# A change to a kernel

A Trainium2 kernel in raw Bass. Each change is traced through the code before it is run; then its result is given, and at the end why.

## The inputs

From the reference program:

~~~python
D_MODEL = 1024
BATCH = 1
SEQ = 512
DEPTH = 1
GRID_W = 64
CTX_LEN = 256
RET_HEADS = 8
RET_QK_DIM = 64
RET_V_DIM = 128
RET_QK_WIDTH = RET_HEADS * RET_QK_DIM
RET_V_WIDTH = RET_HEADS * RET_V_DIM
CHUNK = 128
ROPE_BASE = 10000.0
FOURIER_GROUPS = 4
FOURIER_GROUP_DIM = 128
FOURIER_WIDTH = FOURIER_GROUPS * FOURIER_GROUP_DIM
Q_OFF = 0
K_OFF = Q_OFF + RET_QK_WIDTH
V_OFF = K_OFF + RET_QK_WIDTH
G_OFF = V_OFF + RET_V_WIDTH
F_OFF = G_OFF + RET_V_WIDTH
IN_COLS = F_OFF + FOURIER_WIDTH
N_BRANCHES = 2
FFN_DIM = 2816
CONV_W = 3
N_MOD = 6
EPS = 1e-6
A_GROUPS = 8
A_WIDTH = 1024
A_GROUP_DIM = A_WIDTH // A_GROUPS
N_HEADS = 16
N_KV_HEADS = 4
HEAD_DIM = 64
B_WIDTH = N_HEADS * HEAD_DIM
KV_WIDTH = N_KV_HEADS * HEAD_DIM
WINDOW = 128
BLOCK = 128
N_EXPERTS = 16
CAPACITY_FACTOR = 2
D_EXPERT = 2048
OFF_U = 0
OFF_VA = OFF_U + A_WIDTH
OFF_Q = OFF_VA + A_WIDTH
OFF_K = OFF_Q + B_WIDTH
OFF_VB = OFF_K + KV_WIDTH
OFF_GATE = OFF_VB + KV_WIDTH
_drawn_inputs = setup_inputs
def setup_inputs(seed=0):
    out = dict(first_inputs(seed))
    for name, value in second_inputs(seed + 1).items():
        if name != "x":
            out[name + "_2"] = value
    return out
def setup_inputs(seed=0):
    import zlib
    import numpy as np
    out = dict(_drawn_inputs(seed))
    spreads = {}
    factors = {'b_mod': 4.787,
     'norm1_w': 4.223,
     'b_branch_gate': 8.0,
     'norm2_w': 3.28,
     'conv_b': 8.0,
     'ctx_2': 8.0,
     'c_ctx_2': 6.144,
     'b_ada_2': 5.752,
     'norm1_g_2': 8.0,
     'b_merge_gate_2': 8.0,
     'gmlp_ln_g_2': 8.0,
     'gmlp_ln_b_2': 8.0,
     'b_spatial_2': 8.0,
     'attn_sink_2': 8.0,
     'w_proj_b_2': 3.289,
     'norm2_g_2': 8.0}
    for name, (base, spread) in spreads.items():
        noise = np.random.default_rng([zlib.crc32(name.encode()), seed]).standard_normal(out[name].shape)
        drawn = base * np.exp(spread * noise) if base else spread * noise
        out[name] = __import__('jax').numpy.asarray(drawn.astype(out[name].dtype))
    for name, factor in factors.items():
        out[name] = (out[name] * factor).astype(out[name].dtype)
    return out
~~~

## The kernel

This version passes the check below. Parts that the changes do not touch are left out, as marked.

~~~python
from contextlib import ExitStack
import numpy as np
import concourse.bass as bass
from concourse import mybir
F32 = mybir.dt.float32
F32R = mybir.dt.float32r
ALU = mybir.AluOpType
ACT = mybir.ActivationFunctionType
AX = mybir.AxisListType
P = 128
D = 1024
KT = D // P
L = 512
# ... lines 14 to 27 left out
FG = 4
# ... lines 29 to 41 left out
CONST = {}
# ... lines 43 to 53 left out
def masked(n):
    return [(0, 0)] * (n > 0) + [(min(n, 1) + 1, 1)] * (n < TT - 1)
ACT_TURNS = 3
PE_MODS = 4
# ... lines 58 to 64 stand in the diff
    return sum(min(window(j)[4], ACT_TURNS) if by == "A" else max(window(j)[4] - ACT_TURNS, 0)
               for j in range(i))
class Banks:
    def __init__(self):
        self.tiles, self.where, self.units = [], {}, []
    def add(self, name, by, width=1):
        if width == 2 and len(self.units) % 2:
            self.units.append(None)
        i = len(self.tiles)
        assert name not in self.where, name
        nth = sum(1 for t in self.tiles if t[1] == by) + 1
        self.tiles.append((name, by, len(self.units), nth, width))
        self.where[name] = i
        self.units += [i] * width
    def skip(self, n):
        self.units += [None] * n
# ... lines 81 to 92 left out
def plan_banks():
# ... lines 94 to 104 left out
    for c in range(PE_MODS):
        b.add(("mod1", c), "A")
        b.add(("mod1", "T", c), "D")
        if c in (1, 2):
            b.skip(6)
# ... lines 110 to 115 left out
    b.skip(1)
# ... lines 117 to 137 left out
                b.add(("var", j - 1, g), "A")
    b.skip(2)
    for n in range(KT):
        b.add(("g", n), "A")
# ... lines 142 to 149 stand in the diff
    for n in range(KT):
        b.add(("out1", n), "D")
    norm("n2")
    for j in range(UPN):
# ... lines 154 to 185 left out
    b.skip(4)
    b.add(("vc2", 1), "A")
    b.skip(4)
# ... lines 189 to 204 left out
def build_two_blocks(nc, x, c, ctx, w_mod, w_in, ret_decay_f, ret_decay_b, w_ret_out, w_four_out,
# ... lines 206 to 208 left out
                     consts, rope, dft_len, dft_dim, dist, vectors, ctx_t, w_mod_rows, out):
    banks = plan_banks()
    es = ExitStack()
    with es:
# ... lines 213 to 231 left out
        ps = es.enter_context(nc.psum_tensor("ps", [P, 8 * 512], F32))
# ... lines 233 to 237 left out
        def at(off, *dims, rounded=False):
            n = int(np.prod(dims))
            assert off + n <= AW, (off, n)
            v = (arena_r if rounded else arena)[:, off:off + n]
            if len(dims) == 2:
                v = v.rearrange("p (a b) -> p a b", a=dims[0])
            if len(dims) == 3:
                v = v.rearrange("p (a b c) -> p a b c", a=dims[0], b=dims[1])
            if len(dims) == 4:
                v = v.rearrange("p (a b c d) -> p a b c d", a=dims[0], b=dims[1], c=dims[2])
            return v
        def slot(i, k):
            return slots[i % SLOTS][:, :].rearrange("p (k n) -> p k n", k=k)
        names = """landed0 landed1 landed2 landed3 landed4 landed5 landed6 landed7 chunk_free tile_full freed_a freed_d consts_in
            vecs_in half_low x_squared_odd ctx_in ctx_t_in first_mods bcast_in dve_chain pool_chain ones_ready silu_ready mods_ready high_ready low_ready
            loads_turn merged_high merged_low branch_high branch_low act_high act_low h_plain
            h_rounded h4_ready sq_ready sum_ready quarter_high final_ready root_ready ctx_squared x_squared g_quarter recip_ready scaled h_ready rope_cos rope_in q_ready kw_ready
            decay_ready qdec_ready dist_in table_in table_arg table_exp table_ready o_square g_ready
            merged_ready pair_in0 pair_in1 pair_in2 pair_in3 up_halves_in conv_mid gelu_ready act_ready ln_ready ln_stats ln_root ya_ready exp_done
# ... lines 257 to 263 stand in the diff
        def tile(name):
            w = banks.tiles[banks.where[name]][4]
            k = banks.bank(name)
            return ps[:, k * 512:k * 512 + 512 * w]
        filled = []
        def claim(pe, name):
            for by, count in banks.before(name):
                pe.wait_ge(FREED[by], count)
            return tile(name)
        def fill(name, last):
            assert banks.where[name] == len(filled), name
            filled.append(name)
            last.then_inc(S["tile_full"], 1)
        def wait_full(eng, name):
            eng.wait_ge(S["tile_full"], banks.where[name] + 1)
            return tile(name)
        evacuated = {"A": 0, "D": 0}
        def free(name, by, last):
            _, b, _, nth, _ = banks.tiles[banks.where[name]]
            evacuated[by] += 1
            assert b == by and nth == evacuated[by], name
            if last is None:
                nc.vector.sem_inc(FREED[by], 1)
            else:
                last.then_inc(FREED[by], 1)
        def wait_freed(eng, name):
            _, by, _, nth, _ = banks.tiles[banks.where[name]]
            eng.wait_ge(FREED[by], nth)
# ... lines 292 to 398 left out
        def wait_spent(sp, n):
            if order[n] in ROW_MODS:
                sp.wait_ge(S["mod_summed"], summed_mods(*order[n]))
            elif order[n] in last_tile:
                sp.wait_ge(S["tile_full"], banks.where[last_tile[order[n]]] + 1)
# ... lines 404 to 409 left out
        branches = {"m1": ((11264, FG), (0, KT)), "m2": ((0, KT), (4096, KT))}
# ... lines 411 to 415 left out
        SUM_TO = {2: 6, 3: 4, 4: 6, 6: 6}
# ... lines 417 to 460 left out
        rinvs = [[at(13440 + 512 * (2 * j + g), L) for g in range(2)] for j in range(2)]
        rinvs += [rinvs[0], [at(17792, L), at(10880, L)]]
        band = at(18304, P)
# ... lines 464 to 473 stand in the diff
        def branch_high(tag, p, k):
            return first_highs[tag][:, k, :] if p == 0 and k < 4 else (h_high, h_low)[p][:, k, :]
        act_highs = [at(14336, 4, L, rounded=True), h_high, h_low, at(11264, 2, L, rounded=True)]
# ... lines 477 to 552 left out
        def _(sp):
# ... lines 554 to 583 left out
            sp.wait_ge(S["tile_full"], banks.where["m2", "proj", "b", 1, 3] + 1)
# ... lines 585 to 595 left out
            for j in range(STEPS):
                for r in range(2):
                    if (j, r) == (STEPS - 1, 1):
                        continue
                    if r == 0:
                        sp.wait_ge(S["half_free"], 2 * j + 2)
# ... lines 602 to 619 left out
            for t in range(TT - 1):
                sp.wait_ge(S["out_ready"], 2 * t + 2)
                sp.dma_start(out[0, t * P:(t + 1) * P, :], out_sb[:, t, :]).then_inc(S["stored"], 16)
            for hh in range(2):
                sp.wait_ge(S["out_ready"], 2 * TT - 1 + hh)
                sp.dma_start(out[0, L - P:L, hh * 512:(hh + 1) * 512],
                             out_sb[:, TT - 1, hh * 512:(hh + 1) * 512]).then_inc(S["stored"], 16)
            sp.wait_ge(S["stored"], 16 * (TT + 1))
        @block.tensor
        def _(pe):
# ... lines 630 to 681 left out
            def norm_step(m, tag, width, k):
                first = SUM_TO.get(m, 0)
# ... lines 684 to 706 left out
            def mod_turn(tag, c):
# ... lines 708 to 712 left out
                fill((tag, "T", c), last)
            def mod_step(tag, c):
                w = slot(landed(pe, (tag, c)), KT)
                t = claim(pe, (tag, c))
# ... lines 717 to 720 left out
                fill((tag, c), last)
            def merge(tag):
                ready = 0 if tag == "m1" else FG + KT
                for i, (kind, part, nq) in enumerate(MERGE):
                    name = (tag, kind, part, nq)
                    tiles = [(*name, n) for n in range(4)]
                    if kind == "gate":
                        done = 3 if (tag, i) == ("m2", 0) else 0
                        feature_tiles(name, tiles[done:], h_parts, c0=done * P)
# ... lines 730 to 739 left out
            def route_bias_tile():
                pe.wait_ge(S["router_in"], 16)
                t = claim(pe, "rbias")
# ... lines 743 to 745 left out
                fill("rbias", last)
            def route_step(k):
                if k == 0:
                    pe.wait_ge(S["router_w"], 1)
                r = claim(pe, "router") if k == 0 else tile("router")
# ... lines 751 to 754 left out
                if k == KT - 1:
                    fill("router", last)
            def out_proj(tag, mtag, m, norm_tag):
# ... lines 758 to 762 left out
                for n in range(4, KT):
                    feature_tiles((tag, 1), [(tag, n)], x, c0=n % 4 * P,
# ... lines 765 to 786 left out
            def context_state():
                pe.wait_ge(S["kw_ready"], 4)
                wait_freed(pe, ("vc", 1, CT - 1))
                t = claim(pe, "S").rearrange("p (d j e) -> p d j e", d=2, j=4)
# ... lines 791 to 796 left out
                fill("S", last)
            def half_states():
                wait_freed(pe, ("v", 1, TT - 1))
                wait_freed(pe, ("kt", TT - 1))
                t = claim(pe, "KV").rearrange("p (d j e) -> p d j e", d=2, j=4)
# ... lines 802 to 807 left out
                fill("KV", last)
# ... lines 809 to 817 left out
            def scores(j, c):
                for g in range(2):
                    claim(pe, ("s", j, c, g))
                for i in range(2 * c, 2 * c + 2):
                    for g in range(2):
# ... lines 823 to 826 left out
                        if i % 2:
                            fill(("s", j, c, g), last)
            def weighted(j, g, start):
                t = claim(pe, ("o", j, g)) if start else tile(("o", j, g))
# ... lines 831 to 835 left out
                if not start:
                    fill(("o", j, g), last)
            def carried(j):
# ... lines 839 to 841 left out
                claim(pe, ("o", j, 1))
                for d in range(2):
                    for c in range(2):
                        src = state if c == d else half_state
                        for g in (1, 0):
# ... lines 847 to 850 left out
                            if g == 0 and d + c == 2:
                                fill(("o", j, 0), last)
            def variance(j):
                for g in range(2):
                    wait_freed(pe, ("o", j, g))
                    t = claim(pe, ("var", j, g))
                    fill(("var", j, g), pe.matmul(t, mean_ones[:, 0:P], osqs[g], start=True, stop=True))
# ... lines 858 to 868 left out
                if j:
                    variance(j - 1)
            for n in range(2):
                feature_tiles(("in1", 4 + n), [("g", 4 * n + i) for i in range(4)], h_parts)
# ... lines 873 to 891 stand in the diff
            first_tiles(("up", 0), [("up", 0, n) for n in range(4)], h_parts, "h_ready", 2 * KT)
            for j in range(1, UPN):
                feature_tiles(("up", j), [("up", j, n) for n in range(4)], h_parts)
            for j in range(6):
                kt = 4 if j < 5 else 2
                w = parts_of(("down", j), kt)
                for n in range(KT):
                    t = tile(("down", n)) if j else claim(pe, ("down", n))
# ... lines 900 to 905 left out
                    if j == 5:
                        fill(("down", n), last)
# ... lines 908 to 918 left out
            for i in range(2):
                feature_tiles(("in2", 1), [("u", 4 + i)], h_parts, c0=i * P)
            norm(4, "nf1", L, lambda: feature_tiles(("in2", 1), [("u", 6)], h_parts, c0=2 * P), 6)
            feature_tiles(("in2", 1), [("u", 7)], h_parts, c0=3 * P)
# ... lines 923 to 925 left out
            pe.wait_ge(S["stage2_in"], 16 * 4)
# ... lines 927 to 930 left out
            for cc in range(TT):
                pe.wait_ge(S["ln_ready"], cc + 1)
                for g in range(NG):
                    t = claim(pe, ("mix", g)) if cc == 0 else tile(("mix", g))
                    last = pe.matmul(t[:, cc * P:(cc + 1) * P], va[:, cc, g * P:(g + 1) * P], ws_t[:, g, :],
                                     start=True, stop=True)
                    if cc == TT - 1:
                        fill(("mix", g), last)
            feature_tiles(("in2", 4), [("q2", i) for i in range(1, 4)], h_parts, c0=P)
            feature_tiles(("in2", 5), [("q2", 4 + i) for i in range(4)], h_parts)
            feature_tiles(("in2", 6), [("k2", i) for i in range(2)], h_parts)
            token_tiles(("in2", 6), [("vb", t) for t in range(TT)], h_parts, c0=256, width=256)
            pe.wait_ge(S["h_ready"], 5 * KT)
            feature_tiles(("in2", 6), [("kc2", 1)], hc2_parts, width=LC, c0=P)
            feature_tiles(("in2", 6), [("kc2", 0)], hc2_parts, width=LC)
            token_tiles(("in2", 6), [("vc2", 0)], hc2_parts, c0=256, width=256)
# ... lines 947 to 1015 left out
            def first_gate(n):
                name = ("m2", *MERGE[0])
                feature_tiles(name, [(*name, n)], h_parts, c0=n * P)
# ... lines 1019 to 1022 left out
            for i in range(UNITS + 2):
# ... lines 1024 to 1039 left out
                if i == 0:
                    token_tiles(("in2", 6), [("vc2", 1)], hc2_parts, c0=256, width=256, t0=1)
# ... lines 1042 to 1074 left out
            pe.wait_ge(S["chosen_ready"], 1)
# ... lines 1076 to 1096 left out
            def gather(it, steps=range(STEPS)):
                pe.wait_ge(S["sel_ready"], it + 1)
                for j in steps:
                    for r in range(2):
# ... lines 1101 to 1107 left out
                        elif it == 0 and d == 1:
                            last.then_inc(S["xe_first"], 1)
            def widen(it, j, first, full):
                if it == 0 and first == 0 and j == 0:
                    pe.wait_ge(S["xe_first_kept"], 1)
# ... lines 1113 to 1118 left out
                for r in range(2):
# ... lines 1120 to 1133 left out
                    if it == 0 and first == 0 and r == 0:
                        la.then_inc(S["half_free"], 1)
                        lb.then_inc(S["half_free"], 1)
# ... lines 1137 to 1147 left out
            def weigh(it):
                b0 = weighed_at(it)
                pe.wait_ge(S["hmt_ready"], FQ * it + (FQ if b0 else 2))
                if it == 0:
                    pe.wait_ge(S["rank_masked"], 1)
# ... lines 1153 to 1165 left out
            def spread_rows(it):
                pe.wait_ge(S["x_added"], KT * it)
                for i, src in enumerate((mod_cols2[:, 40:48, 0], cols[:, 3, V1["final"]:V1["final"] + KT])):
# ... lines 1169 to 1171 left out
                    last.then_inc(S["rows_full"], 1)
# ... lines 1173 to 1180 left out
            for it in range(PAIRS):
# ... lines 1182 to 1191 left out
                if it == PAIRS - 1:
                    pe.wait_ge(S["rows_kept"], 4)
# ... lines 1194 to 1233 left out
        def _(act_e):
            A = act_e.activation
            def copy_out(name, dst, func=ACT.Copy, width=512, **kw_):
                t = wait_full(act_e, name)[:, 0:width]
                free(name, "A", A(dst, t, func, **kw_))
# ... lines 1239 to 1279 left out
            def round_h(nth, k, high, src):
                act_e.wait_ge(S["h_plain"], KT * {0: 0, 1: 1, 4: 2}[nth] + k + 1)
                A(high(k, 0, src.shape[2]), src[:, k, :], ACT.Copy).then_inc(S["h_rounded"], 1)
            issued = [0]
            def prepare(name):
                for i in next_splits(issued, name):
# ... lines 1286 to 1291 left out
                    A(slots_r[high_slot(i)][:, 0:n], slots[sl][:, 0:n], ACT.Copy).then_inc(S["high_ready"], 1)
# ... lines 1293 to 1296 left out
            def half_high(kind, i, q):
# ... lines 1298 to 1302 left out
                A(slots_r[high_slot(at_split)][:, c], slots[split[at_split] % RAW][:, c], ACT.Copy).then_inc(
# ... lines 1304 to 1313 left out
            def mod_rows(tag, c):
                if c >= 2:
                    wait_full(act_e, (tag, "T", c - 2))
                copy_out((tag, c), m_sb[:, c % 2, :])
            def rope_raw(tag, i, g, rawbuf, scale):
# ... lines 1319 to 1321 left out
                copy_out((tag, i), rawbuf[i] if g < 8 else rawbuf[:, i % 2, :], ACT.Copy, scale=scale)
            def branch_highs(tag, p, ks):
                for k in ks:
                    A(branch_high(tag, p, k), branch_views[tag][p][:, k, :], ACT.Copy).then_inc(
                        S["branch_high"], 1)
            def merge_gates(tag, vi):
                for i, (kind, part, nq) in enumerate(MERGE):
# ... lines 1329 to 1331 left out
                    if kind == "gate":
                        first = 8 if (tag == "m1") == (part == "a") else 0
                        for n in range(4):
                            if i == 3 and n == 1:
                                if tag == "m1":
                                    wait_freed(act_e, ("z", FG - 1))
# ... lines 1338 to 1341 left out
                            col = V1["b_gate"] + first + 4 * nq + n
                            copy_out((tag, "gate", part, nq, n), merge_views[tag]["ab".index(part)][:, 4 * nq + n, :],
# ... lines 1344 to 1346 left out
                    if i == 4:
                        if tag == "m1":
                            act_e.wait_ge(S["g_ready"], KT)
# ... lines 1350 to 1352 left out
                    if i == 7:
                        wait_full(act_e, (tag, "proj", "a", 1, 3))
                        for k in range(KT):
                            act_e.wait_ge(S["merged_ready"], (0 if tag == "m1" else KT) + k + 1)
                            A(h_high[:, k, :], merge_views[tag][0][:, k, :], ACT.Copy).then_inc(S["merged_high"], 1)
# ... lines 1358 to 1363 left out
            for k in range(0, KT, 2):
# ... lines 1365 to 1368 left out
                copy_out(("xT", k), xT[:, k, :])
# ... lines 1370 to 1390 left out
            A(ea, decay, ACT.Exp).then_inc(S["decay_exp"], 1)
            act_e.wait_ge(S["decay_ready"], 1)
            for d in range(2):
                for t in range(CT):
                    c0 = CONST["age"][0] + 2 * d + t
                    A(ctxw[:, d, t, :], lg[:, 8 * d:8 * d + 8], ACT.Exp, scale=cst[:, c0:c0 + 1]).then_inc(
                        S["decay_exp"], 1)
# ... lines 1398 to 1402 left out
            for t in range(CT):
                copy_out(("kc", t), kc[:, t, :])
# ... lines 1405 to 1411 left out
            def decay_table(h):
                if h >= 4:
                    wait_freed(act_e, ("s", h // 2 - 2, 1, h % 2))
                tb, c0, c1 = tables[h // 2 % 2][h % 2], P, 2 * P
                A(tb[:, 0:c0], dist_sb[:, 0:c0], ACT.Exp, scale=ea[:, 8 + h:9 + h])
                A(tb[:, c1:], dist_sb[:, c1:], ACT.Exp, scale=lg[:, h:h + 1])
                act_e.wait_ge(S["table_arg"], h + 1)
                A(tb[:, c0:c1], tb[:, c0:c1], ACT.Exp).then_inc(S["table_exp"], 1)
            def g_high(q):
# ... lines 1421 to 1426 left out
                A(slots_r[high_slot(g_split)][:, c], slots[split[g_split] % RAW][:, c], ACT.Copy).then_inc(
                    S["g_quarter"], 1)
            def keep_head(j, g):
# ... lines 1430 to 1433 left out
                free(("o", j, g), "A", A(obuf[:, 2 * j + g, :], t, ACT.Copy))
            act_e.wait_ge(S["dist_in"], 32)
# ... lines 1436 to 1439 left out
            A(carry[:, 1, :], qcol[:, 1, :], ACT.Exp, scale=-float(HALF)).then_inc(S["decay_exp"], 1)
# ... lines 1441 to 1443 left out
            for j in range(H1 // 2 + 1):
# ... lines 1445 to 1459 left out
                for g in range(2):
                    if j == 3:
                        act_e.wait_ge(S["o_square"], g + 1)
                    copy_out(("var", j - 1, g), rinvs[j - 1][g], ACT.Sqrt, bias=eps_col)
# ... lines 1464 to 1468 left out
            for n in range(KT):
                if n == 4:
                    prepare(("in1", 5))
                copy_out(("g", n), at(10240 + 512 * n, L), ACT.Silu)
            mod_load("mod1", 5)
            prepare(("in1", 6))
# ... lines 1475 to 1485 stand in the diff
                if k == 0:
                    mod_load("mod1", 11)
                if k == 3:
# ... lines 1489 to 1499 left out
            def round_act(k):
                act_e.wait_ge(S["act_ready"], k + 1 if k < FT - 2 else FT)
                A(act_high(k), act[:, k, :], ACT.Copy).then_inc(S["act_high"], 1)
# ... lines 1503 to 1524 left out
            def first_high(q):
# ... lines 1526 to 1529 left out
                A(slots_r[high_slot(first_in2)][:, c], slots[split[first_in2] % RAW][:, c], ACT.Copy).then_inc(
# ... lines 1531 to 1546 left out
            for k in range(0, KT // 2, 2):
                copy_out(("cT2", k), hc2[:, 2 * k:2 * k + 2, :].rearrange("p a b -> p (a b)"))
# ... lines 1549 to 1553 left out
            for n in range(KT):
# ... lines 1555 to 1561 left out
                copy_out(("u", n), ug[:, n, :], ACT.Gelu_apprx_tanh)
            norm_affine(5, hc2, LC, lambda k: scale_a[:, 1, k:k + 1], lambda k: mod_cols2[:, k, 1:2])
            for hh in range(2):
                prepare(("in2", 2 + hh))
                for t in range(TT):
                    copy_out(("va", hh, t), va[:, t, hh * 512:(hh + 1) * 512], ACT.Gelu_apprx_tanh)
# ... lines 1568 to 1570 left out
            for i in range(2):
                copy_out(("ws", i), ws_t[:, 4 * i:4 * i + 4, :].rearrange("p a b -> p (a b)"))
# ... lines 1573 to 1584 left out
            for t in range(TT):
                copy_out(("vb", t), vb[:, t, :], width=256)
            act_e.wait_ge(S["kdup_ready"], 1)
            t = wait_full(act_e, ("kc2", 0))
            for kv in range(2):
                for o in (0, 64):
                    last = A(kcdup[o:o + 64, kv, :], t[64 * kv:64 * kv + 64, 0:LC], ACT.Copy)
            free(("kc2", 0), "A", last)
            copy_out(("vc2", 0), vcx[:, 0, :], width=256)
# ... lines 1594 to 1613 left out
            def att_keep(i, u):
                act_e.wait_ge(S["at_full"], sum(window(x)[4] for x in range(i)) + u + 1)
                A(prob_ts[i % 2][:, 512 * u:512 * u + 512], ps[:, turn_bank(i, u) * 512:(turn_bank(i, u) + 1) * 512],
                  ACT.Copy).then_inc(S["at_kept_a"], 1)
            def gate_high(q):
# ... lines 1619 to 1623 left out
                last = A(slots_r[high_slot(gate_split)][:, c], slots[split[gate_split] % RAW][:, c], ACT.Copy)
# ... lines 1625 to 1627 left out
            for i in range(UNITS + 1):
# ... lines 1629 to 1631 left out
                if i < UNITS:
                    att_exp(i, 0)
                    if i == 0:
                        copy_out(("vc2", 1), vcx[:, 1, :], width=256)
# ... lines 1636 to 1646 left out
            def keep_tokens(t, hh):
                copy_out(("ht", t, hh), h2_tok[:, t, 512 * hh:512 * hh + 512], scale=recip[:, t:t + 1])
# ... lines 1649 to 1652 left out
            act_e.wait_ge(S["aff_read"], 1)
            free("affT", "A", A(aff_t[0:NE, :], wait_full(act_e, "affT")[0:NE, :], ACT.Copy))
# ... lines 1655 to 1660 left out
            def keep_gathered(it):
                for d in range(4):
                    if it == 0 and d == 0:
                        act_e.wait_ge(S["xe_first"], 1)
# ... lines 1665 to 1669 left out
                    if it == 0 and d == 1:
                        last.then_inc(S["xe_first_kept"], 1)
                last.then_inc(S["xe_low"], 1)
            keep_gathered(0)
            for it in range(PAIRS):
                free_before = LOOP_FREE + it * PAIR_CHUNKS
                if it == PAIRS - 1:
                    for i, dst in enumerate((g2_row, final_row)):
                        act_e.wait_ge(S["rows_full"], i + 1)
                        for hh in range(2):
                            A(dst[:, hh * 512:(hh + 1) * 512], ps[:, (4 + 2 * i + hh) * 512:(5 + 2 * i + hh) * 512],
                              ACT.Copy).then_inc(S["rows_kept"], 1)
# ... lines 1682 to 1688 left out
                for n in range(FQ):
                    act_e.wait_ge(S["hmt_full"], FQ * it + n + 1)
                    A(hmid_t[:, 4 * n:4 * n + 4, :].rearrange("p a b -> p (a b)"),
                      ps[:, (turned_at(it) + n) * 512:(turned_at(it) + n + 1) * 512], ACT.Copy).then_inc(
                          S["hmt_ready"], 1)
                if it + 1 < PAIRS:
                    keep_gathered(it + 1)
                    act_e.wait_ge(S["chunk_free"], free_before + PAIR_CHUNKS)
                    for hh in range(2):
                        A(y_sb[:, hh * 512:(hh + 1) * 512], ps[:, (4 + hh) * 512:(5 + hh) * 512],
                          ACT.Copy).then_inc(S["y_ready"], 1)
# ... lines 1700 to 1709 left out
        def _(ve):
# ... lines 1711 to 1718 left out
            def prepare(name):
                for i in next_splits(issued, name):
                    sl, n = split[i] % RAW, split_words(i)
                    ve.wait_ge(S["high_ready"], i + 1)
                    ve.tensor_tensor(slots_r[sl][:, 0:n], slots[sl][:, 0:n],
                                     slots_r[high_slot(i)][:, 0:n].bitcast(F32), ALU.subtract).then_inc(
# ... lines 1725 to 1735 left out
            def low_h(nth, k, high, low, src, shift=None):
                ve.wait_ge(S["h_rounded"], KT * nth + k + 1)
                if shift is not None:
                    ve.scalar_tensor_tensor(low(k, 0, L), src[:, k, :], shift(k), high(k, 0, L).bitcast(F32),
                                            ALU.add, ALU.subtract).then_inc(S["h_ready"], 1)
                    return
                ve.tensor_tensor(low(k, 0, src.shape[2]), src[:, k, :], high(k, 0, src.shape[2]).bitcast(F32),
                                 ALU.subtract).then_inc(S["h_ready"], 1)
            both_rows = [("mod2", c) for c in range(4)]
            def mod_sum(tag, c):
# ... lines 1746 to 1756 left out
                last.then_inc(S["mod_summed"], 1)
            def mod_columns(tag, c):
                cc, vi = (mod_cols, 0) if tag == "mod1" else (mod_cols2, 3)
                b = cols[:, vi, V1["b_mod"] + 4 * c:V1["b_mod"] + 4 * c + 4]
                if (tag, c) in ROW_MODS:
                    ve.wait_ge(S["mod_summed"], summed_mods(tag, c))
# ... lines 1763 to 1828 left out
                free(name, "D", ve.tensor_tensor(dst.rearrange("p (h e) -> p h e", e=DV), t,
                                                 wide(negmean[:, 4:8].unsqueeze(2), P, 4, DV), ALU.add))
            def merged_rest(tag, k):
                ve.wait_ge(S["merged_high"], (0 if tag == "m1" else KT) + k + 1)
                ve.tensor_tensor(merged_low[tag][:, k, :], merge_views[tag][0][:, k, :],
                                 h_high[:, k, :].bitcast(F32), ALU.subtract).then_inc(S["merged_low"], 1)
            def branch_rest(tag, p):
                done = (0 if tag == "m1" else FG + KT) + (branches[tag][0][1] if p else 0)
                for k in range(branches[tag][p][1]):
                    ve.wait_ge(S["branch_high"], done + k + 1)
                    ve.tensor_tensor(branch_lows[tag][p][:, k, :], branch_views[tag][p][:, k, :],
                                     branch_high(tag, p, k).bitcast(F32), ALU.subtract).then_inc(
# ... lines 1841 to 1859 left out
                        free(name, "D", ve.tensor_tensor(v, t, v, ALU.mult))
# ... lines 1861 to 1870 left out
                    free(name, "D", ve.scalar_tensor_tensor(xT[:, n, :], t, cc[:, gate + n, 0:1], xT[:, n, :],
                                                            ALU.mult, ALU.add))
            def projected(tag, cc):
# ... lines 1874 to 1890 left out
                free("rbias", "D", ve.tensor_copy(route_bias, wait_full(ve, "rbias")[:, 0:NE]))
# ... lines 1892 to 1896 left out
            for k in range(1, KT, 2):
# ... lines 1898 to 1901 left out
                free(("xT", k), "D", ve.tensor_copy(xT[:, k, :], wait_full(ve, ("xT", k))))
            norm_recip(0, "n1", L)
            norm_scale(0, "n1", xT, hT, L)
            def first_low(q):
# ... lines 1906 to 1908 left out
                return ve.tensor_tensor(slots_r[sl][:, c], slots[sl][:, c],
                                        slots_r[high_slot(0)][:, c].bitcast(F32), ALU.subtract)
# ... lines 1911 to 1930 left out
            ve.wait_ge(S["decay_exp"], 1)
# ... lines 1932 to 1943 left out
            ve.wait_ge(S["decay_exp"], 5)
# ... lines 1945 to 1953 left out
            for hh in range(2):
# ... lines 1955 to 1958 left out
                for t in range(TT):
                    centred(("v", hh, t), v1[:, t, hh * 512:(hh + 1) * 512])
                    if (hh, t) == (1, 1):
                        ss = wait_full(ve, "S")
                        free("S", "D", ve.tensor_copy(state[:, :, :, :].rearrange("p d j e -> p (d j e)"), ss))
                        for tt in range(TT):
                            kk = wait_full(ve, ("kt", tt)).rearrange("p (h e) -> p h e", e=DK)
                            free(("kt", tt), "D", ve.tensor_tensor(
# ... lines 1967 to 1973 left out
            def decayed(j, c):
                for g in range(2):
# ... lines 1976 to 1982 left out
                    free(("s", j, c, g), "D", last)
            def carry_states():
                ve.wait_ge(S["decay_exp"], 6)
# ... lines 1986 to 1991 left out
                free("KV", "D", last)
# ... lines 1993 to 2000 left out
            for i, q in enumerate((2, 3, 0, 1)):
                ve.wait_ge(S["g_quarter"], i + 1)
                c = slice(q * SLOT // 4, (q + 1) * SLOT // 4)
                last = ve.tensor_tensor(slots_r[sl][:, c], slots[sl][:, c],
                                        slots_r[high_slot(g_split)][:, c].bitcast(F32), ALU.subtract)
# ... lines 2006 to 2013 left out
            for n in range(KT):
# ... lines 2015 to 2017 left out
                ve.tensor_tensor(obuf[:, n, :], at(10240 + 512 * n, L), obuf[:, n, :], ALU.mult).then_inc(
                    S["g_ready"], 1)
                if n == 4:
                    mod_sum("mod1", 4)
            for t in range(2):
                wait_freed(ve, ("f", t))
                b = wait_full(ve, ("f", t + 2))
                last = ve.tensor_tensor(f_tok[:, 2 + t, :], f_tok[:, t, :], b, ALU.subtract)
                if t:
                    last.then_inc(S["f_ready"], 1)
                free(("f", t + 2), "D", ve.tensor_tensor(f_sums[:, t, :], f_tok[:, t, :], b, ALU.add))
            wait_freed(ve, ("f", TT - 1))
            ve.tensor_tensor(f_tok[:, 0, :], f_sums[:, 0, :], f_sums[:, 1, :], ALU.add)
            ve.tensor_tensor(f_tok[:, 1, :], f_sums[:, 0, :], f_sums[:, 1, :], ALU.subtract).then_inc(
                S["f_ready"], 1)
            mod_sum("mod1", 5)
            prepare(("in1", 6))
            mod_columns("mod1", 4)
# ... lines 2036 to 2044 stand in the diff
            ve.wait_ge(S["mods_ready"], 1)
            norm_scale(2, "n2", xT, hT, L, lambda k: scale_a[:, 2, k:k + 1],
                       split_h=(2, *h_parts, lambda k: mod_cols[:, 24 + k, 0:1]))
# ... lines 2048 to 2050 left out
            def act_rest(k0):
                for k in range(k0, min(k0 + 4, FT)):
                    ve.wait_ge(S["act_high"], k + 1)
                    ve.tensor_tensor(act_low_v[:, k, :], act[:, k, :], act_high(k).bitcast(F32),
                                     ALU.subtract).then_inc(S["act_low"], 1)
            mod_sum("mod2", UP_MODS[0])
            for j in range(UPN):
                for n in range(4):
# ... lines 2059 to 2063 left out
                    free(("up", j, n), "D", ve.scalar_tensor_tensor(
# ... lines 2065 to 2087 left out
            for n in range(KT):
                residual([("down", n)], 40, mod_cols, n)
                for q in {0: (0,), KT - 1: (1, 2, 3)}.get(n, ()):
# ... lines 2091 to 2093 left out
                    last = ve.tensor_tensor(slots_r[sl][:, c], slots[sl][:, c],
                                            slots_r[high_slot(first_in2)][:, c].bitcast(F32), ALU.subtract)
# ... lines 2096 to 2099 left out
            def context(k):
                free(("cT2", k), "D", ve.tensor_copy(hc2[:, 2 * k:2 * k + 2, :].rearrange("p a b -> p (a b)"),
# ... lines 2102 to 2119 left out
            ve.wait_ge(S["stage2_in"], 16 * 4)
# ... lines 2121 to 2134 left out
            for g in range(NG):
# ... lines 2136 to 2138 left out
                free(("mix", g), "D", ve.tensor_tensor(
# ... lines 2140 to 2194 left out
            def gate_low(q):
# ... lines 2196 to 2198 left out
                last = ve.tensor_tensor(slots_r[sl][:, c], slots[sl][:, c],
                                        slots_r[high_slot(gate_split)][:, c].bitcast(F32), ALU.subtract)
# ... lines 2201 to 2235 left out
            free("router", "D", ve.tensor_tensor(aff, r, wide(recip[:, 0:TT].unsqueeze(2), P, TT, NE), ALU.mult))
# ... lines 2237 to 2239 left out
            ve.tensor_tensor(aff, aff, wide(top.unsqueeze(2), P, TT, NE), ALU.subtract).then_inc(
# ... lines 2241 to 2247 left out
            for i in range(CAP // 8):
# ... lines 2249 to 2251 left out
                if i == 0:
                    ins.then_inc(S["aff_read"], 1)
                    ve.wait_ge(S["aff_read"], 1)
# ... lines 2255 to 2258 left out
            ve.tensor_tensor(chosen[0:NE, :], rt_work[0:NE, :], aff_t[0:NE, :], ALU.not_equal).then_inc(
                S["chosen_ready"], 1)
            ve.wait_ge(S["chosen_ready"], 1)
# ... lines 2262 to 2264 left out
            free("slotT", "D", ve.tensor_tensor(slot_of[:, :, :].rearrange("p a b -> p (a b)"),
# ... lines 2266 to 2299 left out
            ve.tensor_tensor(rank[0:NE, :], rank[0:NE, :], chosen[0:NE, :], ALU.mult).then_inc(S["rank_masked"], 1)
# ... lines 2301 to 2325 left out
            ve.wait_ge(S["rows_kept"], 4)
# ... lines 2327 to 2338 left out
        def _(po):
# ... lines 2340 to 2344 left out
            def rope_cosines(tag, i, g, cs, rawbuf, rcosbuf):
# ... lines 2346 to 2349 left out
                po.tensor_tensor(rcosbuf[:, i % 2, :], plain, cs[:, 0, :], ALU.mult).then_inc(
# ... lines 2351 to 2357 left out
            po.dma_start(dist_sb, dist[:, 0:3 * P]).then_inc(S["dist_in"], 16)
            po.dma_start(tpos, dist[:, 3 * P:3 * P + HALF]).then_inc(S["dist_in"], 16)
            po.wait_ge(S["dist_in"], 32)
            po.wait_ge(S["decay_ready"], 2)
            wait_full(po, ("v", 0, TT - 1))
            def table_argument(h):
                if h >= 4:
                    wait_freed(po, ("s", h // 2 - 2, 1, h % 2))
                c0, c1 = P, 2 * P
                tb, d = tables[h // 2 % 2][h % 2][:, c0:c1], dist_sb[:, c0:c1]
# ... lines 2368 to 2390 left out
                    table_diagonal(h)
                if j != 1:
                    decay_queries(max(j - 1, 0))
            decay_queries(H1 // 2 - 1)
# ... lines 2395 to 2401 stand in the diff
                    po.wait_ge(S["sq_ready"], KT * NTH_SQUARES[m] + k + 1)
                    if k > 1:
                        po.wait_ge(S["sum_ready"], SUMMED[m] + k - 1)
                    po.tensor_tensor(squares(m, k), squares(m, k), squares(m, k - 1),
# ... lines 2406 to 2426 left out
            po.dma_start(ln_rows[:, 0, :], gmlp_ln_g_2[0].partition_broadcast(P)).then_inc(S["stage2_in"], 16)
            po.dma_start(ln_rows[:, 1, :], gmlp_ln_b_2[0].partition_broadcast(P)).then_inc(S["stage2_in"], 16)
            po.dma_start(bs_rows[:, :, :], b_spatial_2[0].partition_broadcast(P)).then_inc(S["stage2_in"], 16)
            po.dma_start(ws_raw[:, :, :], w_spatial_2[0].rearrange("g p q -> p g q")).then_inc(
                S["stage2_in"], 16)
# ... lines 2432 to 2447 left out
def rope_table(angles, signs):
    return np.stack([np.cos(angles), signs[:, None] * np.sin(angles)], 1)
def shape_constants():
    f = np.float32
    c = np.zeros((P, NCONST), f)
# ... lines 2453 to 2455 left out
    p, n = np.arange(P)[:, None], np.arange(P)[None, :]
    put("ident", p == n)
    mask = np.zeros((P, 2, P), f)
    mask[:, 0] = np.where(n >= p, 0.0, -1e30)
    mask[:, 1] = np.where(n <= p, 0.0, -1e30)
    put("mask", mask.reshape(P, 2 * P))
    put("iota", np.arange(CAP)[None, :] + 1)
    put("slotcol", np.arange(P)[:, None] % CAP + 1)
    put("age", np.concatenate([LC - 1 - p, LC - 1 - P - p, p, P + p], 1))
    sel = np.zeros((P, 2), f)
# ... lines 2466 to 2469 left out
    t = np.arange(L)
    row, col = (t // 64).astype(f), (t % 64).astype(f)
    inv = (f(10000.0) ** (-np.arange(16, dtype=f) / f(16))).astype(f)
    a1 = np.concatenate([row[None] * inv[:, None], col[None] * inv[:, None]], 0)
    a1 = np.tile(a1, (4, 1)).astype(np.float64)
    r1 = rope_table(a1, np.where(np.arange(P) % 64 < 32, 1.0, -1.0)).astype(f)
# ... lines 2476 to 2483 stand in the diff
    return dict(consts=c, rope=r1,
                dft_len=np.ascontiguousarray(dl).astype(f),
                dft_dim=dd.astype(f), dist=dist.astype(f))
_INS = ["x", "c", "ctx", "c_ctx", "w_mod", "b_mod", "norm1_w", "w_in", "ret_decay_f", "ret_decay_b",
# ... lines 2488 to 2492 left out
def rows_of_outputs(w):
    return np.ascontiguousarray(w[0].T.reshape(12, 4, P, D).swapaxes(1, 2))
# ... lines 2495 to 2499 left out
def steps_of_pairs(w):
    rows = w.shape[2] // STEPS // P
    w = w.reshape(PAIRS, 2, STEPS, P, rows, w.shape[3])
    return np.ascontiguousarray(w.transpose(0, 2, 3, 4, 1, 5)).reshape(PAIRS, STEPS, P, 2 * SLOT)
def columns_of(v):
    return v.reshape(-1, P).T
def vector_columns(w):
    cols = np.zeros((P, 4, P), np.float32)
    first = dict(c=w["c"], c_ctx=w["c_ctx"], norm1=w["norm1_w"], norm2=w["norm2_w"], final=w["final_norm_w"],
# ... lines 2509 to 2512 left out
    for i, rows, at in ((0, first, V1), (1, dict(w0=conv[0], w1=conv[1]), V2),
# ... lines 2514 to 2518 left out
def rows_by_partition(a):
    return np.ascontiguousarray(a.reshape(-1, P, a.shape[-1]).swapaxes(0, 1))
def chunks_of_columns(w):
    w = w.reshape(w.shape[0] // P, P, w.shape[1] // 512, 512)
    return np.ascontiguousarray(w.transpose(2, 1, 0, 3))
VECTORS = ["c_ctx", "b_mod", "norm1_w", "b_branch_gate", "norm2_w", "conv_w", "conv_b", "final_norm_w",
           "b_ada_2", "norm1_g_2", "b_merge_gate_2", "norm2_g_2", "final_g_2"]
def kernel(**inputs):
# ... lines 2527 to 2530 left out
    tensors = {n: np.ascontiguousarray(inputs[n]) for n in _INS} | shape_constants()
# ... lines 2532 to 2536 left out
    first = tensors["w_mod"][0, :, 0:512 * PE_MODS].reshape(D, 2, PE_MODS, 256).swapaxes(1, 2)
    tensors["w_mod"] = chunks_of_columns(first.reshape(D, 512 * PE_MODS))
# ... lines 2539 to 2554 left out
~~~

## The check

Each version is built for the chip and then run in the instruction-level simulator with its race detector on. The run must end, and the outputs must be finite and agree with the reference within bounds. A version can fail by a data race, a semaphore race, a deadlock, NaN or inf, wrong values, a read of memory that it has not written, or a refusal by the build. The simulator fills memory that was never written with NaN and refuses most reads of bytes that still belong to an earlier tile.

## Change 1, to the kernel above

~~~diff
--- before.py
+++ after.py
@@ -58,7 +58,8 @@
 ROW_MODS = ([("mod1", c) for c in range(PE_MODS, 12)]
             + [("mod2", c) for c in (4, 5, 0, 6, 1, 7, 2, 8, 3, 9, 10, 11)])
 UP_MODS = [c for tag, c in ROW_MODS if tag == "mod2"]
-FA_PARTS = ((2, 256, 256), (3, 512, 256), (0, 0, 128), (1, 128, 128))
+FA_PARTS = ((2, 256, 128, 1, 2), (3, 512, 128, 1, 2), (0, 0, 64, 0, 4), (1, 128, 64, 2, 4))
+NYQ = L // 2
 def turn_bank(i, u):
     return 6 + (u + (window(i)[4] == 4)) % 2
 def turns_before(i, by):
@@ -142,8 +143,7 @@
     for t in range(TT):
         b.add(("f", t), "AD"[t // 2])
     for g in range(FG):
-        for m in range(2):
-            b.add(("fa", g, m), "A")
+        b.add(("fa", g), "A")
     for g in range(FG):
         b.add(("z", g), "D")
     merge("m1")
@@ -257,7 +257,7 @@
             kdup_ready as_half as_full nm_ready sink_arg sink_exp at_full at_kept_a at_kept_d
             r_ready pv_full pv_free row_ready aff_exp router_in router_w aff_ready rank_ready sel_ready wsel_full
             wsel_ready xe_full xe_low xe_high gate_full up_full silu_done hm_ready hmt_full hmt_ready y_ready sc_full x_added
-            f_ready stored decay_exp stage2_in mod_summed half_free xe_first xe_first_kept aff_read chosen_ready rank_masked last0 last1 last2 last3 late0 late1 late2 rows_full rows_kept
+            f_ready sine_kept stored decay_exp stage2_in mod_summed half_free xe_first xe_first_kept aff_read chosen_ready rank_masked last0 last1 last2 last3 late0 late1 late2 rows_full rows_kept
             yg_ready tok_full tok_squared tok_root tok_recip out_ready rows_in mod_landed0 mod_landed1 mod_landed2""".split()
         S = {n: es.enter_context(nc.semaphore(n)) for n in names}
         FREED = {"A": S["freed_a"], "D": S["freed_d"]}
@@ -464,10 +464,11 @@
         g_split = split.index(chunk_at["in1", 4])
         f_tok = at(5120, TT, 512)
         f_sums = at(11264, 2, 512)
-        fa = at(7168, FG, 2, L)
+        fa = at(7168, FG, L)
+        sine_part = at(9216, FG, NYQ)
         z = at(11264, FG, L)
         dftd = at(13312, 2, P)
-        dft_cols = at(14336, 2, 768)
+        dft_cols = at(14336, 768)
         act = at(0, FT, L)
         act_low_v = at(0, FT, L, rounded=True)
         first_highs = {"m1": at(9216, 4, L, rounded=True), "m2": at(16384, 4, L, rounded=True)}
@@ -873,19 +874,18 @@
             token_tiles(("in1", 6), [("f", t) for t in range(TT)], h_parts)
             pe.wait_ge(S["dist_in"], 64)
             for g in range(FG):
-                for m in range(2):
-                    t = claim(pe, ("fa", g, m))
-                    for k, c0, n in FA_PARTS:
-                        pe.wait_ge(S["f_ready"], 1 if k >= 2 else 2)
-                        o = c0 if k < 2 else 256
-                        last = pe.matmul(t[:, o:o + n], f_tok[:, k, g * P:(g + 1) * P], dft_cols[:, m, c0:c0 + n],
-                                         start=(k != 3), stop=(k != 2))
-                    fill(("fa", g, m), last)
+                t = claim(pe, ("fa", g)).rearrange("p (m k) -> p m k", m=2)
+                for k, c0, n, first, step in FA_PARTS:
+                    pe.wait_ge(S["f_ready"], 1 if k >= 2 else 2)
+                    last = pe.matmul(t[:, :, first:NYQ:step], f_tok[:, k, g * P:(g + 1) * P],
+                                     dft_cols[:, c0:c0 + 2 * n].rearrange("p (m n) -> p m n", m=2),
+                                     start=(k != 3), stop=(k != 2))
+                fill(("fa", g), last)
             for g in range(FG):
                 t = claim(pe, ("z", g))
-                wait_freed(pe, ("fa", g, 1))
-                pe.matmul(t, dftd[:, 0, :], fa[:, g, 0, :], start=True, stop=False)
-                fill(("z", g), pe.matmul(t, dftd[:, 1, :], fa[:, g, 1, :], start=False, stop=True))
+                wait_freed(pe, ("fa", g))
+                pe.matmul(t[:, NYQ + 1:L], dftd[:, 1, :], fa[:, g, NYQ + 1:L], start=True, stop=True)
+                fill(("z", g), pe.matmul(t[:, 0:NYQ + 1], dftd[:, 0, :], fa[:, g, 0:NYQ + 1], start=True, stop=True))
             merge("m1")
             out_proj("out1", "m1", 2, "n2")
             norm(2, "n2", L, k0=6)
@@ -1475,11 +1475,12 @@
             for t in range(2):
                 copy_out(("f", t), f_tok[:, t, :])
             mod_load("mod1", 6)
+            act_e.wait_ge(S["g_ready"], 8)
             for g in range(FG):
-                for m in range(2):
-                    if g == 0 and m == 0:
-                        act_e.wait_ge(S["g_ready"], 8)
-                    copy_out(("fa", g, m), fa[:, g, m, :])
+                copy_out(("fa", g), fa[:, g, :])
+            for g in range(FG):
+                A(sine_part[:, g, 1:NYQ], wait_full(act_e, ("z", g))[:, NYQ + 1:L], ACT.Copy).then_inc(
+                    S["sine_kept"], 1)
             merge_gates("m1", 0)
             prepare(("out1", 0))
             def between_out1(k):
@@ -2036,9 +2037,11 @@
             mod_columns("mod1", 5)
             for g in range(FG):
                 t = wait_full(ve, ("z", g))
-                ve.tensor_copy(z[:, g, :].rearrange("p (r four) -> p four r", four=4)[:, 0:4:2, :],
-                               t[:, 0:256].rearrange("p (j r) -> p j r", j=2))
-                free(("z", g), "D", ve.tensor_copy(z[:, g, 1:L:2], t[:, 256:512]))
+                ve.tensor_copy(z[:, g, 0:NYQ + 1:NYQ], t[:, 0:NYQ + 1:NYQ])
+                ve.wait_ge(S["sine_kept"], g + 1)
+                ve.tensor_tensor(z[:, g, 1:NYQ], t[:, 1:NYQ], sine_part[:, g, 1:NYQ], ALU.add)
+                free(("z", g), "D", ve.tensor_tensor(z[:, g, L - 1:NYQ:-1], t[:, 1:NYQ], sine_part[:, g, 1:NYQ],
+                                                     ALU.subtract))
             merged_tiles("m1")
             projected("out1", mod_cols)
             norm_recip(2, "n2", L)
@@ -2395,7 +2398,7 @@
             wait_full(po, ("o", H1 // 2 - 1, 1))
             po.dma_start(silu_row[:, 0, :], c[0].partition_broadcast(P)).then_inc(S["rows_in"], 16)
             po.wait_ge(S["g_ready"], KT)
-            po.dma_start(dft_cols[:, :, :], dft_len).then_inc(S["dist_in"], 16)
+            po.dma_start(dft_cols[:, :], dft_len).then_inc(S["dist_in"], 16)
             po.dma_start(dftd[:, :, :], dft_dim).then_inc(S["dist_in"], 16)
             def sum_squares(m):
                 for k in range(1, SUM_TO[m] + 1):
@@ -2476,8 +2479,10 @@
     k = np.arange(L)
     w = 2 * np.pi * ((k[:, None] * k[None, :]) % L) / L
     s = 1.0 / np.sqrt(L * 128.0)
-    dl = np.stack([np.cos(w), np.sin(w)], 1) * s
-    dl = np.concatenate([dl[0:P, :, 0::4], dl[0:P, :, 2::4], dl[0:P, :, 1::2], dl[P:2 * P, :, 1::2]], 2)
+    cs, sn = np.cos(w) * s, np.sin(w) * s
+    lone = np.concatenate([cs[0:P, L // 2:L // 2 + 1], sn[0:P, 4:L // 2:4]], 1)
+    dl = np.concatenate([cs[0:P, 0:L // 2:4], lone, cs[0:P, 2:L // 2:4], sn[0:P, 2:L // 2:4]]
+                        + [v[o:o + P, 1:L // 2:2] for o in (0, P) for v in (cs, sn)], 1)
     wd = 2 * np.pi * ((p * n) % P) / P
     dd = np.stack([np.cos(wd), -np.sin(wd)], 1)
     dist = np.concatenate([np.arange(3 * P)[None, :] - P - p, np.tile(np.arange(1, HALF + 1), (P, 1))], 1)
~~~

### Trace

1. Hunks in order.
   - `FA_PARTS` gains a column count, first and step. `NYQ` = 256.
   - `plan_banks` replaces eight `("fa", g, m)` tiles by four `("fa", g)`.
   - `sine_kept` is a new semaphore.
   - `fa` shrinks to words 7168..9216, `sine_part` takes 9216..10240, and `dft_cols` shrinks to 14336..15104.
   - The PE `fa` and `z` loops change.
   - ACT copies four `fa` tiles, then the sine halves of the four `z` tiles.
   - DVE rebuilds `z` from the two halves.
   - The Pool DMA takes a 2-D `dft_cols`.
   - The host table `dl` has a new order.

2. Does the table match `FA_PARTS`? `cs[0:P, 0:256:4]` is 64 columns and `lone` is 1 + 63 = 64, so columns 0..127 serve k=0. The `2::4` cosines and sines fill 128..255 for k=1. The odd cosines and sines of rows 0..127 fill 256..511 for k=2, and those of rows 128..255 fill 512..767 for k=3. The total of 768 matches `at(14336, 768)` and the DMA.

3. Output positions of the `fa` matmuls: `t` is viewed as [P, 2, 256]. For k=2, `1:256:2` gives 128 places per m, against an rhs of [P, 2, 128]. For k=0, `0:256:4` gives 64, and for k=1, `2:256:4` gives 64. Every place 0..511 is written. Word 256 holds the Nyquist cosine, because `lone` begins with it, and 257..511 hold sines 1..255. Frequency 256 is a multiple of 4, so using `f_tok[:, 0]`, the sum of all four tiles, is right.

4. Accumulation bits: k=2 starts and k=3 adds to the same columns before k=0 issues its start. The Trainium skill's PSUM page says a start clears bits over the bank but keeps the data. The odd sums are complete by then, and k=0 and k=1 each write once. Nothing is lost.

5. `z` on PE: columns 257..511 come from `dftd[:, 1, :]`, which is minus sine, on `fa` 257..511, 255 columns on each side. Columns 0..256 come from `dftd[:, 0, :]`, 257 columns. Both are single start/stop groups on disjoint columns. All operands are plain F32 through `at` without `rounded`, and each start address is a multiple of 4 bytes.

6. Values of `z`: words 0 and 256 are copied from C. Words 1..255 are C + S. `z[:, g, L - 1:NYQ:-1]` runs 511 down to 257, 255 words, receiving C(k) - S(k) at 512 - k. Cosine is even and sine odd in k, so the transform is right. All 512 words are written. Each two-input instruction has one PSUM input and one SBUF input, which is legal for VectorE. A negative step is an ordinary access pattern there.

7. SBUF overlaps: is `sine_part` overwritten too early? `first_highs["m1"]` starts at 9216, exactly on it. In `merge_gates`, `wait_freed(act_e, ("z", FG - 1))` stands at i=3, n=1. That free rides on the subtraction of g=3, after every DVE read of `sine_part`, and VectorE is FIFO. The `branch_highs` call is in left-out lines; the printed wait covers a call after it. The writes of `fa` stay inside the old `fa` range and keep the `g_ready` wait of 8. `f_tok` ends at 7168, and `dftd` at 13312..13568 is clear of both.

8. Semaphore values: ACT adds 1 to `sine_kept` per g, giving 1, 2, 3, 4. DVE waits for 1, then 2 or 3 in the middle, then 4. There is one producer in order, so no other increment meets these waits. `f_ready`, `dist_in` and `g_ready` keep their counts.

9. Could the new ACT waits close a cycle? ACT waits for z(0) to be full. PE needs `("fa", 0)` freed, which ACT has done, and the bank of z(0). Eight units before z(0) is f(0), since four `f` and four `fa` tiles lie between; f(0) and f(1) are freed by A, f(2) and f(3) by D earlier. `fa` reuses the banks of g(4..7), also freed by A. DVE reaches the `z` loop after `prepare(("in1", 6))`, whose ACT half was issued before. No cycle appears in the printed lines.

10. Bank rotation: everything after `fa` moves by four units, which keeps the parity needed by width 2. Named tiles wait through `banks.before`. Attention and the expert loop also use fixed banks such as `turn_bank` 6 and 7. Most of the planner lines around them are left out, so no finding rests on this.

11. Who touches a `z` bank at once? ACT for g=0: `A(sine_part[:, g, 1:NYQ], wait_full(act_e, ("z", g))[:, NYQ + 1:L], ACT.Copy)`. Its only gate is `tile_full`. DVE for g=0: `t = wait_full(ve, ("z", g))`, then `ve.tensor_copy(z[:, g, 0:NYQ + 1:NYQ], t[:, 0:NYQ + 1:NYQ])`. Its only gate is that same count, and `ve.wait_ge(S["sine_kept"], g + 1)` comes one instruction later. When the second matmul lands, both engines may begin to read the same 2 KiB bank on all 128 partitions. ACT reads 255 words, DVE two.

12. Does any other edge separate them? For g=1, DVE has waited for `sine_kept` 1, which says nothing of ACT's second copy. At g=3 it has waited for 3, while copy 4 is open. ACT waits on nothing from DVE in this loop. The two reads are unordered on every trip. The PSUM page of the Trainium skill counts a ScalarE read against a VectorE read of one bank and quadrant as a collision, disjoint columns included, with wrong data for the readers. The old loop had DVE alone reading `z`. The later add and subtract are behind `sine_kept`, so only the Nyquist copy is exposed.

13. Does the free protect reuse? It is on the DVE subtraction, which follows `sine_kept`, so PE cannot overwrite what ACT still reads. The fault is confined to the read pair.

14. Weighing: tables, shapes, flags, values, overlaps and counts agree. The one fault the printed lines support is the unordered ACT and DVE read of each `z` bank. It is a bank conflict, and no byte is written by either party. If the detector counts only pairs with a write, the version should pass, since the values are right. The shifted rotation is a second, unseen risk. The forecast is a PSUM bank conflict at the first `z` tile, with real doubt because both accesses are reads.

Verdict before the run: it fails with a data race (chance of passing: 50 in 100).

### Result

The version failed with a data race.

~~~text
PsumBankConflict: PSUM bank conflict (core 0): DVE READ(ps) and the earlier Activation READ(ps) both use PSUM bank 0, partitions 0-31, and nothing orders them: the earlier instruction is Activation instruction #152 and engine DVE is only synchronized with Activation instructions through #148.
Prior Instruction I-10083 : ACT Activation wait:S[tile_full]>=95 out=[dt.float32@arena_set+9217:[[18432, 128], [1, 255]]] in=[dt.float32@ps_set+257:[[4096, 128], [1, 255]], 0, 1, 0] func=ActivationFunctionType.Copy  update:S[sine_kept]++1
Current Instruction I-11887 : DVE TensorCopy wait:S[tile_full]>=95 out=[dt.float32@arena_set+11264:[[18432, 128], [256, 2]]] in=[dt.float32@ps_set:[[4096, 128], [256, 2]]] 
~~~

## Trying a fix

Steps 11 and 12 found it: ACT #152 reads `ps` from word 257, DVE reads words 0 and 256, both behind only `tile_full` 95. DVE's Activation bound is #148. The Nyquist copy needs `sine_kept` first; moving that existing wait up covers all four groups.

~~~diff
--- before.py
+++ after.py
@@ -2038,6 +2038,6 @@
             for g in range(FG):
                 t = wait_full(ve, ("z", g))
+                ve.wait_ge(S["sine_kept"], g + 1)
                 ve.tensor_copy(z[:, g, 0:NYQ + 1:NYQ], t[:, 0:NYQ + 1:NYQ])
-                ve.wait_ge(S["sine_kept"], g + 1)
                 ve.tensor_tensor(z[:, g, 1:NYQ], t[:, 1:NYQ], sine_part[:, g, 1:NYQ], ALU.add)
                 free(("z", g), "D", ve.tensor_tensor(z[:, g, L - 1:NYQ:-1], t[:, 1:NYQ], sine_part[:, g, 1:NYQ],
~~~

Every DVE read of a `z` bank now follows ACT's read of it, and the free still follows both. Counts stay 1 to 4, and ACT waits on nothing from DVE between its four sine copies, so no cycle appears. Values do not change. The main doubt is hidden so far: dropping four units moves every later tile by four banks, while attention and the expert loop use fixed banks, and most of the planner lines around them are left out. Chance of passing: 77 in 100.

The patched version failed with a data race.

~~~text
PsumBankConflict: PSUM bank conflict (core 0): Activation READ(ps) and the earlier PE WRITE(ps) both use PSUM bank 2, partitions 0-31, and nothing orders them: the earlier instruction is PE instruction #4488 and engine Activation is only synchronized with PE instructions through #4484. Two engines may not access one 2048-byte PSUM bank within the same 32-partition quadrant at the same time, reads included and whether or not their bytes overlap (here partitions 0-127 on PE and 0-127 on Activation): the bank is one single-ported RAM per partition and the hardware does not arbitrate. On trn2 the NEFF runs to completion and NRT reports TRAINIUM_NC_ERROR_TYPE_PSUM_COLLISION (NRT_EXEC_COMPLETED_WITH_ERR, code 1004), a colliding read can return corrupted data and a colliding Activation or DVE write is mostly dropped; measured for every pairing of a PE write, an Activation read or write and a DVE read or write in one block, clean across quadrants and across banks. Order the two with a semaphore wait, or put them on different banks. (neuron-cc's scheduler fences such pairs, in a pass concours
~~~

### A second try, on top of the first

The first fault is gone: the new message names Activation and PE on bank 2, not DVE and Activation on bank 0. It is cut before the instructions, so the pair is unnamed. Activation's read follows PE #4488, while Activation is synchronized only through #4484. Change 1 replaced eight `fa` units by four in `plan_banks`, and no skip made up the loss. Every rotated tile from `z` on moved by four banks modulo eight. Later code does not move: `turn_bank` returns 6 or 7, and other reads name `ps` banks directly. The two sets now likely overlap where a left-out handoff relied on the old places; the high PE number fits a place well past `z`. A repair can restore the unit count. A skip directly after the `fa` tiles gives `z` and everything later its old unit and bank.

~~~diff
--- before.py
+++ after.py
@@ -145,4 +145,5 @@
     for g in range(FG):
         b.add(("fa", g), "A")
+    b.skip(4)
     for g in range(FG):
         b.add(("z", g), "D")
~~~

Four `fa` units and four skipped ones total the former eight, so later fixed and rotated banks meet as in the passing kernel. `z` reuses the `fa` banks, freed by ACT before PE writes. The first four `m1` tiles return to the `f` banks over skipped units; PE already passed `f_ready` 2, which follows those reads. Fill order and counts stay. A remaining risk is that the unseen pair has another source. Chance of passing: 88 in 100.

The patched version passed the check.

The run confirms both hunks together; it was not made on a chip. The first try tested the moved wait alone, and it removed the first conflict. `b.skip(4)` was not run alone, and which pair met on bank 2 stays a guess at left-out lines. The patch cures rather than quiets: the waits order the reads, and the skip restores the old bank places. It gives up the four units saved.

## Why change 1 failed

The rule comes from the messages and the PSUM page alike: two engines may not use one bank and quadrant together, even when both only read. In the kernel before, DVE alone read the `z` tiles, so their fill and free were enough. The increment of `sine_kept` rides on ACT's read itself, so a wait for it orders whatever DVE read follows.

The second fault seems to follow a rule of its own, inferred from the patch that passed, since the message is cut and the fixed-bank lines are left out. Where rotated tiles share PSUM with accesses that name a bank outright, a change in the number of units moves only the rotated ones. The waits of `claim` come from the planner's own tiles, so a meeting with a fixed bank needs a handoff of its own, and such a handoff may hold only for the places it was written for. By this account, the eight `fa` units had kept those places.

A chip could be harmed too. The PSUM page measures ScalarE-read with VectorE-read on one bank and quadrant, disjoint columns included, as `PSUM_COLLISION` with mostly wrong data for the readers. How often these two short reads would overlap is not run.

The trace in hindsight. Steps 11 and 12 decided the first failure. Step 1 has one small slip: `FA_PARTS` already held a column count, so it gains only the first place and the step. Step 14's doubt, "If the detector counts only pairs with a write", is settled: the first message names READ against READ. Its "second, unseen risk" was real: with the read pair ordered, a bank conflict remained, and the patched version, which restores the four units, passed. Step 10 was right to mark the rotation as resting on left-out planner lines, but its kept parity did not make the shift safe. Step 13's "The fault is confined to the read pair" holds for the `z` banks only. Step 7 partly left the placement of `branch_highs` to unseen lines, and step 9 spoke only for the printed waits. The patched version met no fault from either.

To carry over. When a second engine starts to read a PSUM tile, check that each access of the first engine to the same bank and 32-partition quadrant is ordered against it, read against read and disjoint columns included. A wait placed for the copied data may come after an earlier short read of the same bank. When a change alters how many units a bank rotation uses, keep the total, or recheck each later place where rotated tiles meet fixed banks.
